# A change to a kernel

A Trainium2 kernel in raw Bass. Each change is traced through the code before it is run; then its result is given, and at the end why.

## The inputs

From the reference program:

~~~python
D_MODEL = 1024
BATCH = 1
SEQ = 256
DEPTH = 2
CHUNK = 64
N_META = 16
CONV_WIDTH = 31
POOL_WINDOWS = (2, 4, 8, 16)
N_POOL_GROUPS = len(POOL_WINDOWS)
POOL_GROUP = D_MODEL // N_POOL_GROUPS
D_FF = 2816
N_EXPERTS = 8
TOP_K = 2
D_FF_EXPERT = 3584
N_MIX_A = (DEPTH + 1) // 2
N_MIX_B = DEPTH // 2
N_DENSE = (DEPTH + 1) // 2
N_MOE = DEPTH // 2
RMS_EPS = 1e-6
LN_EPS = 1e-5
DEPTH_2 = 1
HEAD_DIM = 64
NSA_HEADS = 8
NSA_KV_GROUPS = 2
NSA_HPG = NSA_HEADS // NSA_KV_GROUPS
NSA_WIDTH = NSA_HEADS * HEAD_DIM
NSA_KV_WIDTH = NSA_KV_GROUPS * HEAD_DIM
CMP_LEN = 32
CMP_STRIDE = 16
CMP_HIDDEN = 2 * HEAD_DIM
SLC_BLOCK = 64
SLC_TOPN = 16
WINDOW = 512
MOBA_HEADS = 8
MOBA_WIDTH = MOBA_HEADS * HEAD_DIM
MOBA_BLOCK = 256
MOBA_TOPK = 3
TOTAL_HEADS = NSA_HEADS + MOBA_HEADS
Q_CHUNK = 32
COL_WIDTHS = (NSA_WIDTH, 6 * NSA_KV_WIDTH, 3 * NSA_HEADS, NSA_WIDTH, 3 * MOBA_WIDTH, MOBA_WIDTH, 2 * D_MODEL)
DEPTH_3 = 1
LRU_W = 256
LRU_BLOCKS = 4
LRU_BLOCK_W = LRU_W // LRU_BLOCKS
def setup_inputs(seed=0):
    out = dict(first_inputs(seed))
    for name, value in second_inputs(seed + 1).items():
        if name != "x":
            out[name + "_2"] = value
    for name, value in third_inputs(seed + 2).items():
        if name != "x":
            out[name + "_3"] = value
    return out
def setup_inputs(seed=0):
    import zlib
    import numpy as np
    out = dict(_drawn_inputs(seed))
    spreads = {}
    factors = {'cmp_pe_k_2': 8.0,
     'norm_mix_g_3': 5.151,
     'lru_ba_3': 26.22,
     'lru_bx_3': 8.0,
     'mlstm_ig_b_3': 64.0,
     'norm_ffn_g_3': 5.549,
     'final_norm_g_3': 7.673}
    for name, (base, spread) in spreads.items():
        noise = np.random.default_rng([zlib.crc32(name.encode()), seed]).standard_normal(out[name].shape)
        drawn = base * np.exp(spread * noise) if base else spread * noise
        out[name] = __import__('jax').numpy.asarray(drawn.astype(out[name].dtype))
    for name, factor in factors.items():
        out[name] = (out[name] * factor).astype(out[name].dtype)
    return out
~~~

## The kernel

This version passes the check below. Parts that the changes do not touch are left out, as marked.

~~~python
from contextlib import ExitStack
import numpy as np
import concourse.bass as bass
from concourse import mybir
F32 = mybir.dt.float32
U32 = mybir.dt.uint32
I32 = mybir.dt.int32
ALU = mybir.AluOpType
ACT = mybir.ActivationFunctionType
AX = mybir.AxisListType
P = 128
D = 1024
KD = D // P
META = 16
SEQ = 256
T0 = META + SEQ
CONVW = 31
FF = 2816
KF = FF // P
E_FF = 3584
KE = E_FF // P
NE = 8
CAP = 80
MAX_ITEMS = NE + 2 * SEQ // CAP
WIDE = 256
CH = 12
RING = 7
PE_TAPS = 16
NEG = -1.0e30
EPS = 1e-6
LN_EPS = 1e-5
CMP_N = 15
VECS = [
# ... lines 34 to 40 left out
VOFF = {}
NV = 0
# ... lines 43 to 45 left out
STAGES = [
# ... lines 47 to 51 left out
BOFF = {}
NBLK = 0
# ... lines 54 to 57 left out
MOE_BLK = KE * KD + 4 * KE
MOE_CH = MOE_BLK // CH
assert MOE_BLK % CH == 0 and MOE_CH % RING == 0
C_MOE = BOFF["moe"] // CH
C_POST = C_MOE + NE * MOE_CH
AHEAD = RING - 1
N_POST = -(-(-(-NBLK // CH) - C_POST - AHEAD) // RING) * RING + AHEAD
NCH = C_POST + N_POST
def nsa_slope(g, p):
    return float(np.float32(2.0 ** (-8.0 * (2 * (4 * g + p) + 1) / 16)))
def moba_slope(h):
    return float(np.float32(2.0 ** (-8.0 * (2 * h + 2) / 16)))
def program(nc, w_stream, vec_in, h_in, out):
    with ExitStack() as ctx:
        def sb(name, shape, dt=F32):
            return ctx.enter_context(nc.sbuf_tensor(name, shape, dt))
        def sem(name):
            return ctx.enter_context(nc.semaphore(name))
        ps = ctx.enter_context(nc.psum_tensor("ps", [P, 8, 512], F32))
# ... lines 77 to 88 left out
        ident = sb("ident", [P, P])
# ... lines 90 to 100 left out
        iota_cap = sb("iota_cap", [P, CAP])
        iota16 = sb("iota16", [P, 16])
        def vcol(name, j=0, n=1, rows=P):
            return vec[0:rows, VOFF[name] + j:VOFF[name] + j + n]
# ... lines 105 to 111 left out
        x_tok = big[:, 2560:2560 + 2 * D].rearrange("p (t d) -> p t d", t=2)
        x_item = big[:, 4608:4608 + KD * CAP].rearrange("p (k c) -> p k c", k=KD)
        y_item = big[:, 5248:5248 + KD * CAP].rearrange("p (k c) -> p k c", k=KD)
        hid_item = big[:, 0:KE * CAP].rearrange("p (k c) -> p k c", k=KE)
        y_tok = big[:, 5888:5888 + D]
        pick = big[:, 6912:6912 + 2 * CAP].rearrange("p (t c) -> p t c", t=2)
        pick2 = big[:, 7072:7072 + 2 * CAP].rearrange("p (t c) -> p t c", t=2)
        wpick = big[:, 7232:7232 + 2 * CAP].rearrange("p (t c) -> p t c", t=2)
        wpick2 = big[:, 7392:7392 + 2 * CAP].rearrange("p (t c) -> p t c", t=2)
        w_row = big[:, 7552:7552 + SEQ]
# ... lines 122 to 133 left out
        gap = small[:, 48:64].rearrange("p (t e) -> p t e", t=2)
# ... lines 135 to 142 left out
        at12 = small[:, 248:252]
# ... lines 144 to 171 left out
        S = {}
# ... lines 173 to 202 left out
        QA, KC, VC, KS, KW, ZA, QB, KB, ZB, MG = 0, 4, 5, 6, 7, 8, 12, 16, 20, 24
# ... lines 204 to 206 left out
        def taken(taker, stage, p):
            return S[f"{stage}_{taker[p]}"], taker[:p + 1].count(taker[p])
        @block.sync
        def _(sp):
            def slot(c):
                return ring[:, c % RING, :]
# ... lines 213 to 247 left out
        def _(pe):
# ... lines 249 to 251 left out
            def claim(b):
                if b in bank_owner:
                    pe.wait_ge(*bank_owner.pop(b))
            def block_of(b):
                c = b // CH
                first = c != at_chunk[0]
                if first:
# ... lines 259 to 262 left out
                    elif c < C_POST + AHEAD:
                        pe.wait_ge(moe_landed[c % RING], items[0] * (16 * (MOE_CH // RING)) + 16)
                    else:
                        pe.wait_ge(post_landed[c % RING], 16 * ((c - C_POST - AHEAD) // RING + 1))
                return ring[:, c % RING, (b % CH) * WIDE:(b % CH + 1) * WIDE], first
            def begun(first, mm):
                if first:
                    mm.then_inc(pre_begun if at_chunk[0] < C_MOE else post_begun, 1)
            def pair(b0, kt, src, t, bank, done, inputs=None):
                claim(bank)
                claim(bank + 1)
                for k in range(kt):
# ... lines 275 to 277 left out
                    for half in range(2):
# ... lines 279 to 282 left out
                        if k == kt - 1:
                            mm.then_inc(done, 1)
            def token_pair(b0, src, bank, done):
                claim(bank)
                claim(bank + 1)
                for k in range(KD):
                    w, first = block_of(b0 + k)
                    for t in range(2):
                        mm = pe.matmul(ps[:, bank + t, 0:WIDE], src[:, k, t * P:(t + 1) * P], w,
                                       start=(k == 0), stop=(k == KD - 1))
                        if t == 0:
                            begun(first, mm)
                        if k == KD - 1:
                            mm.then_inc(done, 1)
            def sum_squares(i, t):
                for k in range(KD):
                    pe.wait_ge(S["sq_ready"], 8 * i + k + 1)
                    mm = pe.matmul(ps[:, 7, 0:t], ones[:, 0:P], sq[:, k, 0:t], start=(k == 0), stop=(k == KD - 1))
                mm.then_inc(S["sum_done"], 1)
            def after_norm(i):
                return lambda k: pe.wait_ge(S["normed"], 8 * i + k + 1)
            pe.wait_ge(S["consts_ready"], 1)
            pe.wait_ge(S["vec_landed"], 16)
            sum_squares(0, T0)
            def conv_tile(j):
                pe.wait_ge(S["glu_done"], j + 1)
                pe.wait_ge(S["diag_ready"], PE_TAPS * (j + 1))
                claim(6)
                for tap in range(PE_TAPS):
                    mm = pe.matmul(ps[:, 6, 0:T0], diag[:, j % 2, tap, :], conv_u[:, j, tap:tap + T0],
                                   start=(tap == 0), stop=(tap == PE_TAPS - 1))
                mm.then_inc(S["conv_done"], 1)
                bank_owner[6] = (S["conv_ready"], j + 1)
            for j in range(8):
                b = 2 * (j % 3)
                pair(BOFF["pw1"] + j * KD, KD, lambda k: hn[:, k, :], T0, b, S["pw1_done"],
                     after_norm(0) if j == 0 else None)
                bank_owner[b] = (S["glu_done"], j + 1)
# ... lines 321 to 329 left out
            for j in range(4):
                b = 2 * (j % 3)
                pair(BOFF["pw2"] + j * KD, KD, lambda k: sq[:, k, :], T0, b, S["pw2_done"],
                     (lambda k: pe.wait_ge(S["ln_silu"], k + 1)) if j == 0 else None)
                bank_owner[b] = (S["h1_ready"], 2 * j + 1)
                bank_owner[b + 1] = (S["h1_ready"], 2 * j + 2)
            def ffn(n, norm_i, t, hidden, b_in, b_out):
                sum_squares(norm_i, t)
                for p in range(KF):
                    b = 2 * (p % 3)
                    pair(b_in + p * KD, KD, lambda k: hn[:, k, 0:t], t, b, S["ffn_gu"],
                         after_norm(norm_i) if p == 0 else None)
                    bank_owner[b] = (S["ffn_sig"], n * KF + p + 1)
                    bank_owner[b + 1] = (S["ffn_hid"], n * KF + p + 1)
                for j in range(4):
                    b = 2 * (j % 3)
                    pair(b_out + j * KF, KF, lambda k: hidden[:, k, 0:t], t, b, S["ffn_down"],
                         (lambda k: pe.wait_ge(S["ffn_hid"], n * KF + k + 1)) if j == 0 else None)
                    bank_owner[b] = (S["ffn_out"], 8 * n + 2 * j + 1)
                    bank_owner[b + 1] = (S["ffn_out"], 8 * n + 2 * j + 2)
            ffn(0, 2, T0, hid0, BOFF["ffn0_in"], BOFF["ffn0_out"])
            sum_squares(3, T0)
            for g in range(4):
                b = 2 * (g % 3)
                pe.wait_ge(S["pooled"], g + 1)
                pair(BOFF["pool"] + 2 * g, 2, lambda k: sq256[:, 2 * g + k, :], SEQ, b, S["pool_done"])
                bank_owner[b] = (S["x_ready"], 2 * g + 1)
                bank_owner[b + 1] = (S["x_ready"], 2 * g + 2)
# ... lines 358 to 364 left out
            pe.wait_ge(S["chosen"], 1)
            pe.matmul(ps[:, 6, 16:24], upto[:, :], hot[:, 0, :], start=True, stop=True)
            pe.matmul(ps[:, 6, 24:32], ones[:, 0:P], hot[:, 0, :], start=True, stop=False)
            pe.matmul(ps[:, 6, 24:32], upto[:, :], hot[:, 1, :], start=False, stop=True)
            pe.matmul(ps[:, 6, 32:40], ones[:, 0:P], hot[:, 0, :], start=True, stop=False)
            pe.matmul(ps[:, 6, 32:40], ones[:, 0:P], hot[:, 1, :], start=False, stop=True)\
              .then_inc(S["ranks_done"], 1)
            pe.wait_ge(S["x_ready"], 8)
            for t in range(2):
                for k in range(KD):
                    mm = pe.transpose(ps[:, 2 * t + k // 4, (k % 4) * P:(k % 4 + 1) * P],
                                      hn[:, k, t * P:(t + 1) * P], ident[:, :])
                mm.then_inc(S["xt_done"], 1)
            bank_owner.clear()
            pe.wait_ge(S["xt_ready"], 2)
            assert at_chunk[0] == C_MOE - 1
            pe.wait_ge(S["table_ready"], 1)
            items.append(pe.value_load(table[0:1, 16:17], min_val=NE, max_val=MAX_ITEMS))
            with pe.Fori(0, items[0]) as i:
                blk = [0, -1]
                def moe_block():
                    b, blk[0] = blk[0], blk[0] + 1
                    c = b // CH
                    first = c != blk[1]
                    blk[1] = c
                    s = (C_MOE + c) % RING
                    if first:
                        pe.wait_ge(moe_landed[s], i * (16 * (MOE_CH // RING)) + 16 * (c // RING + 1))
                    return ring[:, s, (b % CH) * WIDE:(b % CH + 1) * WIDE], first
                def moe_pair(kt, src, bank, done):
                    for k in range(kt):
                        w, first = moe_block()
                        for half in range(2):
                            mm = pe.matmul(ps[:, bank + half, 0:CAP], w[:, half * P:half * P + P], src[:, k, :],
                                           start=(k == 0), stop=(k == kt - 1))
                            if half == 0 and first:
                                mm.then_inc(moe_begun, 1)
                            if k == kt - 1:
                                mm.then_inc(done, 1)
                pe.wait_ge(S["picks_ready"], i + 1)
                pe.wait_ge(S["moe_out"], i * 4 + 1)
                for k in range(KD):
                    for t in range(2):
                        mm = pe.matmul(ps[:, k // 4, (k % 4) * CAP:(k % 4 + 1) * CAP],
                                       x_tok[:, t, k * P:(k + 1) * P], pick[:, t, :], start=(t == 0), stop=(t == 1))
                mm.then_inc(S["pick_done"], 1)
                for t in range(2):
                    mm = pe.transpose(ps[0:CAP, 2, t * P:(t + 1) * P], wpick[:, t, :], ident[:, :])
                mm.then_inc(S["wt_done"], 1)
                pe.wait_ge(S["pick_ready"], i + 1)
                for p in range(KE):
                    if p == 1:
                        pe.wait_ge(S["wt_ready"], i + 1)
                    if p >= 3:
                        pe.wait_ge(S["moe_sig"], i * KE + (p - 2))
                        pe.wait_ge(S["moe_hid"], i * KE + (p - 2))
                    moe_pair(KD, x_item, 2 * (p % 3), S["moe_gu"])
                pe.wait_ge(S["moe_hid"], i * KE + KE)
                for j in range(4):
                    if j == 3:
                        pe.wait_ge(S["moe_y"], i * 4 + 1)
                    moe_pair(KE, hid_item, 2 * (j % 3), S["moe_down"])
                for j in range(4):
                    pe.wait_ge(S["moe_y"], i * 4 + (j + 1))
                    for k in (2 * j, 2 * j + 1):
                        mm = pe.transpose(ps[0:CAP, 6 + k // 4, (k % 4) * P:(k % 4 + 1) * P], y_item[:, k, :],
                                          ident[:, :])
                    if j % 2:
                        mm.then_inc(S["moe_yt_done"], 1)
                for k in range(KD):
                    if k % 4 == 0:
                        pe.wait_ge(S["moe_yt"], i * 2 + (k // 4 + 1))
                    mm = pe.matmul(ps[:, k // 2, (k % 2) * SEQ:(k % 2 + 1) * SEQ], y_tok[0:CAP, k * P:(k + 1) * P],
                                   w_row[0:CAP, :], start=True, stop=True)
                    if k % 2:
                        mm.then_inc(S["moe_sum"], 1)
            at_chunk[0] = C_POST - 1
            pe.wait_ge(S["moe_all"], 1)
            sum_squares(5, SEQ)
            sum_squares(6, SEQ)
            for p in range(23):
                b = 2 * (p % 3)
                if p < 20:
                    pair(BOFF["w_in2"] + p * KD, KD, lambda k: hn256[:, k, :], SEQ, b, S["in2_done"],
                         after_norm(6) if p == 0 else None)
                else:
                    token_pair(BOFF["w_in2"] + p * KD, hn256, b, S["in2_done"])
                bank_owner[b] = bank_owner[b + 1] = taken(taker2, "in2", p)
            for t in range(2):
                for k in range(KD):
                    mm = pe.matmul(ps[:, 6, t * 24:(t + 1) * 24], hn256[:, k, t * P:(t + 1) * P],
                                   vcol("w_gates", k * 24, 24), start=(k == 0), stop=(k == KD - 1))
            mm.then_inc(S["gl_done"], 1)
            pe.wait_ge(S["in2_act"], taker2.count("act"))
            pe.wait_ge(S["in2_dve"], taker2.count("dve"))
            bank_owner.clear()
            for kv in range(2):
                src = proj[:, KC + kv, :]
                pe_off = VOFF["pev" if kv else "pek"]
                for l in range(32):
                    w, first = block_of(BOFF["cmp"] + 16 * kv + l // 2)
                    for g in range(2):
                        lo = 64 * g
                        lw = w[lo:lo + 64, (l % 2) * P:(l % 2) * P + P]
                        mm = pe.matmul(ps[:, 2 * kv + g, 0:CMP_N], lw,
                                       src[lo:lo + 64, l:l + 16 * (CMP_N - 1) + 1:16],
                                       start=(l == 0), stop=(l == 31))
                        begun(g == 0 and l % 2 == 0 and first, mm)
# ... lines 473 to 475 left out
            for kv in range(2):
                pe.wait_ge(S["cmp_h_ready"], 2 * kv + 2)
                for g in range(2):
                    hidc = cmp_h[:, 2 * kv + g, 0:CMP_N]
                    if kv == 0:
                        mm = pe.matmul(ps[64 * g:64 * g + 64, 6, 64:64 + CMP_N], vcol("w2k", 0, 64), hidc,
                                       start=True, stop=True)
                    else:
                        mm = pe.matmul(ps[0:CMP_N, 7, 64 * g:64 * g + 64], hidc, vcol("w2v", 0, 64),
                                       start=True, stop=True)
            mm.then_inc(S["cmp_kv_done"], 1)
            pe.wait_ge(S["cmp_kv_ready"], 2)
            pe.wait_ge(S["gates_ready"], 1)
            def scores(s):
# ... lines 490 to 493 left out
                for p in range(4):
                    bank = 2 * (s % 2) + p % 2
                    if kind == "nsa":
                        lo = 64 * g
# ... lines 498 to 500 left out
                    else:
# ... lines 502 to 504 left out
                        key = proj[lo:lo + 64, KB + hd // 2, 0:n]
                    mm = pe.matmul(ps[:, bank, (p // 2) * 256:(p // 2) * 256 + n], q, key, start=True, stop=True)
                mm.then_inc(S["score_done"], 1)
            def turn(s):
                j, kind, i, g, br = subs[s]
                pe.wait_ge(S["prob_ready"], s + 1)
                for kt in range(turns[s]):
                    u = turns_before[s] + kt
                    if u >= 2:
                        pe.wait_ge(S["turned"], u - 1)
                    for p in range(4):
                        if br == "cmp":
                            mm = pe.transpose(ps[0:CMP_N, 4 + u % 2, p * P:(p + 1) * P],
                                              soft[:, s % 2, p, 0:CMP_N], ident[:, :])
                        else:
                            mm = pe.transpose(ps[:, 4 + u % 2, p * P:(p + 1) * P],
# ... lines 521 to 640 left out
            for hd in range(4):
                lo = 64 * (hd % 2)
                pe.wait_ge(S["ml_p"], hd + 1)
                for bank, lws in ((6, (v3[:, 0, 64 * hd:64 * hd + 64], v3[:, 1, 64 * hd:64 * hd + 64])),
                                  (7, (ones[:, 0:64], ones[:, 0:64]))):
                    o = ps[lo:lo + 64, bank, (hd // 2) * SEQ:(hd // 2 + 1) * SEQ]
                    pe.matmul(o, lws[0], sb_w[:, hd, 0:SEQ], start=True, stop=False)
                    mm = pe.matmul(o[:, P:SEQ], lws[1], sb_w[:, hd, SEQ:3 * P], start=False, stop=True)
            mm.then_inc(S["ml_nd_done"], 1)
            pe.wait_ge(S["lru_in"], 1)
# ... lines 651 to 663 left out
            for j in range(4):
                b = 2 * (j % 3)
                pair(BOFF["w_o3"] + j * KD, KD, lambda k: hn256[:, k, :], SEQ, b, S["wo3_done"])
                bank_owner[b] = (S["x3_ready"], 2 * j + 1)
                bank_owner[b + 1] = (S["x3_ready"], 2 * j + 2)
# ... lines 669 to 673 left out
        def _(act):
            steps = [0]
            def step(ins):
                steps[0] += 1
                ins.then_inc(S["act_step"], 1)
                act.wait_ge(S["act_step"], steps[0])
            def norm(i, src, t, ready):
                for k in range(KD):
                    ready(k)
                    act.activation(sq[:, k, 0:t], src[:, k, 0:t], ACT.Square).then_inc(S["sq_ready"], 1)
                act.wait_ge(S["var_ready"], i + 1)
                act.activation(var[:, 0:t], var[:, 0:t], ACT.Sqrt).then_inc(S["std_ready"], 1)
            act.dma_start(h[:, :, :], h_in).then_inc(S["h_landed"], 16)
            act.dma_start(vec[:, :], vec_in).then_inc(S["vec_landed"], 16)
            act.wait_ge(S["h_landed"], 16)
            norm(0, h, T0, lambda k: None)
            act.wait_ge(S["vec_landed"], 16)
            for j in range(8):
# ... lines 692 to 694 left out
                act.activation(gate_sb[:, j % 2, :], ps[:, 2 * (j % 3) + 1, 0:T0], ACT.Sigmoid,
                               bias=vcol("b_pw1", 8 + j)).then_inc(S["glu_sig"], 1)
            norm(1, conv_y, T0, lambda k: act.wait_ge(S["xc_ready"], k + 1))
            for k in range(KD):
                act.wait_ge(S["normed"], 8 * 1 + k + 1)
                act.activation(sq[:, k, :], conv_y[:, k, :], ACT.Silu, bias=vcol("ln_b", k)).then_inc(S["ln_silu"], 1)
            norm(2, h, T0, lambda k: act.wait_ge(S["h1_ready"], max(k + 1, 8)))
            def ffn(n, t):
                for p in range(KF):
                    act.wait_ge(S["ffn_gu"], n * 2 * KF + 2 * p + 2)
                    if p >= 2:
                        act.wait_ge(S["ffn_hid"], n * KF + p - 1)
                    act.activation(gate_sb[:, p % 2, 0:t], ps[:, 2 * (p % 3), 0:t], ACT.Silu).then_inc(S["ffn_sig"], 1)
            ffn(0, T0)
            norm(3, h, T0, lambda k: act.wait_ge(S["ffn_out"], k + 1))
            norm(4, x, SEQ, lambda k: act.wait_ge(S["x_ready"], 8))
            act.wait_ge(S["gap_ready"], 1)
            act.activation(gap[:, :, 1:2], gap[:, :, 0:1], ACT.Exp).then_inc(S["gap_exp"], 1)
            for t in range(2):
                act.wait_ge(S["xt_done"], t + 1)
                act.activation(x_tok[:, t, :].rearrange("p (b c) -> p b c", b=2), ps[:, 2 * t:2 * t + 2, :], ACT.Copy)\
                   .then_inc(S["xt_ready"], 1)
            act.wait_ge(S["table_ready"], 1)
            items = act.value_load(table[0:1, 16:17], min_val=NE, max_val=MAX_ITEMS)
            with act.Fori(0, items) as i:
                act.wait_ge(S["wt_done"], i + 1)
                act.activation(w_row[0:CAP, :], ps[0:CAP, 2, 0:SEQ], ACT.Copy).then_inc(S["wt_ready"], 1)
                for p in range(KE):
                    act.wait_ge(S["moe_gu"], i * (2 * KE) + (2 * p + 2))
                    if p >= 2:
                        act.wait_ge(S["moe_hid"], i * KE + (p - 1))
                    act.activation(gate_sb[:, p % 2, 0:CAP], ps[:, 2 * (p % 3), 0:CAP], ACT.Silu)\
                       .then_inc(S["moe_sig"], 1)
                for j in range(4):
                    act.wait_ge(S["moe_down"], i * 8 + (2 * j + 2))
                    b = 2 * (j % 3)
                    act.activation(y_item[:, 2 * j:2 * j + 2, :], ps[:, b:b + 2, 0:CAP], ACT.Copy)\
                       .then_inc(S["moe_y"], 1)
            norm(5, x, SEQ, lambda k: act.wait_ge(S["moe_all"], 1))
            norm(6, x, SEQ, lambda k: act.wait_ge(S["normed"], 8 * 5 + k + 1))
            for p in range(20):
                if taker2[p] != "act":
                    continue
                act.wait_ge(S["in2_done"], 2 * p + 2)
                b = 2 * (p % 3)
                act.activation(proj[:, 2 * p:2 * p + 2, :], ps[:, b:b + 2, 0:SEQ],
                               ACT.Silu if 2 * p < MG else ACT.Sigmoid).then_inc(S["in2_act"], 1)
            act.wait_ge(S["gl_done"], 1)
            act.activation(gates, ps[:, 6, 0:48], ACT.Sigmoid).then_inc(S["gates_ready"], 1)
            act.wait_ge(S["cmp_pe_ready"], 1)
            for kv in range(2):
                act.wait_ge(S["cmp_pe_ready"], kv + 1)
                for g in range(2):
                    act.activation(cmp_h[:, 2 * kv + g, 0:CMP_N], ps[:, 2 * kv + g, 0:CMP_N], ACT.Silu,
                                   bias=cmp_pe[:, kv:kv + 1]).then_inc(S["cmp_h_ready"], 1)
            def exps(s):
                j, kind, i, g, br = subs[s]
                act.wait_ge(S["s_ready"], s + 1)
                n = CMP_N if br == "cmp" else (i + 1) * P
                for p in range(4):
                    ins = act.activation(soft[:, s % 2, p, 0:n], soft[:, s % 2, p, 0:n], ACT.Exp,
                                         bias=stats[:, s % 2, 1, p:p + 1], accum_out=stats[:, s % 2, 2, p:p + 1])
                ins.then_inc(S["exp_ready"], 1)
            def copies(s):
                j, kind, i, g, br = subs[s]
                for kt in range(turns[s]):
                    u = turns_before[s] + kt
                    act.wait_ge(S["turn_done"], u + 1)
                    if j >= 1:
                        act.wait_ge(S["pv_done"], j)
                    rows_n = CMP_N if br == "cmp" else P
                    act.activation(probT[0:rows_n, prob_slot[br] + kt, :], ps[0:rows_n, 4 + u % 2, :], ACT.Copy)\
                       .then_inc(S["turned"], 1)
            exps(0)
            for s in range(len(subs)):
                if s + 1 < len(subs):
                    exps(s + 1)
                copies(s)
            norm(7, zo, SEQ, lambda k: act.wait_ge(S["wo2_ready"], k + 1))
            norm(8, x, SEQ, lambda k: act.wait_ge(S["normed"], 8 * 7 + k + 1))
            for p in range(19):
                if taker3[p] != "act":
# ... lines 777 to 818 left out
            act.activation(lru_t[:, 0, :, :], ps[:, 7, :].rearrange("p (k t) -> p k t", k=2), ACT.Abs)\
               .then_inc(S["fl_ready"], 1)
            norm(9, x, SEQ, lambda k: act.wait_ge(S["x3_ready"], k + 1))
            ffn(1, SEQ)
            norm(10, x, SEQ, lambda k: act.wait_ge(S["ffn_out"], 8 + k + 1))
        @block.vector
        def _(dve):
            steps = [0]
            def step(ins):
                steps[0] += 1
                ins.then_inc(S["dve_step"], 1)
                dve.wait_ge(S["dve_step"], steps[0])
            def inverse_root(i, t, eps):
                dve.wait_ge(S["sum_done"], i + 1)
                dve.tensor_scalar(var[:, 0:t], ps[:, 7, 0:t], 1.0 / D, eps, ALU.mult, ALU.add)\
                   .then_inc(S["var_ready"], 1)
                dve.wait_ge(S["std_ready"], i + 1)
                step(dve.reciprocal(rstd[:, 0:t], var[:, 0:t]))
            def norm(i, src, dst, gain, t, eps=EPS):
                inverse_root(i, t, eps)
                for k in range(KD):
                    dve.scalar_tensor_tensor(out=dst[:, k, 0:t], in0=src[:, k, 0:t], scalar=vcol(gain, k),
                                             in1=rstd[:, 0:t], op0=ALU.mult, op1=ALU.mult).then_inc(S["normed"], 1)
# ... lines 842 to 877 left out
            def ffn(n, norm_i, res, gain, t, hidden):
                norm(norm_i, res, hn, gain, t)
                for p in range(KF):
                    dve.wait_ge(S["ffn_sig"], n * KF + p + 1)
                    dve.tensor_tensor(hidden[:, p, 0:t], ps[:, 2 * (p % 3) + 1, 0:t], gate_sb[:, p % 2, 0:t],
                                      ALU.mult).then_inc(S["ffn_hid"], 1)
                for m in range(KD):
                    dve.wait_ge(S["ffn_down"], 8 * n + m + 1)
                    b = 2 * (m // 2 % 3) + m % 2
                    dve.tensor_tensor(res[:, m, 0:t], ps[:, b, 0:t], res[:, m, 0:t], ALU.add)\
                       .then_inc(S["ffn_out"], 1)
# ... lines 889 to 891 left out
            for g in range(4):
                src, width, at = hn[:, 2 * g:2 * g + 2, :], 1, 0
                if g:
                    dve.wait_ge(S["pooled"], g)
                for dst in (pool_a, pool_b, pool_a, pool_b)[:g + 1]:
                    at += width
                    step(dve.tensor_tensor(dst[:, :, at:T0], src[:, :, at:T0], src[:, :, at - width:T0 - width],
                                           ALU.add))
                    src, width = dst, 2 * width
                dve.scalar_tensor_tensor(out=sq256[:, 2 * g:2 * g + 2, :], in0=src[:, :, META:T0],
                                         scalar=1.0 / width, in1=hn[:, 2 * g:2 * g + 2, META:T0],
                                         op0=ALU.mult, op1=ALU.subtract).then_inc(S["pooled"], 1)
# ... lines 904 to 911 left out
            for t in range(2):
                step(dve.max(top[:, t, :], logit[:, t, :]))
                step(dve.max_index(idx_u[:, t, :], top[:, t, :], logit[:, t, :]))
            step(dve.tensor_copy(top_i, idx_u[:, :, :]))
            dve.tensor_tensor(gap[:, :, 0:1], top[:, :, 1:2], top[:, :, 0:1], ALU.subtract)\
               .then_inc(S["gap_ready"], 1)
            dve.wait_ge(S["gap_exp"], 1)
            step(dve.tensor_scalar(gap[:, :, 2:3], gap[:, :, 1:2], 1.0, None, ALU.add))
            step(dve.reciprocal(gap[:, :, 3:4], gap[:, :, 2:3]))
            step(dve.tensor_tensor(gap[:, :, 4:5], gap[:, :, 3:4], gap[:, :, 1:2], ALU.mult))
            for t in range(2):
                dve.tensor_scalar(hot1[:, t, :], iota16[:, 0:NE], top_i[:, t, 0:1], None, ALU.is_equal)
                step(dve.tensor_scalar(hot2[:, t, :], iota16[:, 0:NE], top_i[:, t, 1:2], None, ALU.is_equal))
            dve.tensor_tensor(hot, hot1, hot2, ALU.add).then_inc(S["chosen"], 1)
            dve.wait_ge(S["ranks_done"], 1)
            count = small[:, 252:260]
            step(dve.tensor_copy(count, ps[:, 6, 32:40]))
            step(dve.tensor_scalar(over, count, float(CAP), 1.0, ALU.is_gt, ALU.add))
            for n in range(2, -(-SEQ // CAP)):
                step(dve.scalar_tensor_tensor(out=over, in0=count, scalar=float(n * CAP), in1=over,
                                              op0=ALU.is_gt, op1=ALU.add))
            step(dve.tensor_tensor_scan(ends, ones[:, 0:NE], over, 0.0, ALU.mult, ALU.add))
            step(dve.tensor_scalar(owner, iota16[:, :], ends[:, 0:1], None, ALU.is_ge))
            for e in range(1, NE):
                step(dve.scalar_tensor_tensor(out=owner, in0=iota16[:, :], scalar=ends[:, e:e + 1], in1=owner,
                                              op0=ALU.is_ge, op1=ALU.add))
            step(dve.tensor_copy(table[:, 0:16], owner))
            dve.tensor_copy(table[:, 16:17], ends[:, NE - 1:NE]).then_inc(S["table_ready"], 1)
            step(dve.tensor_tensor(begins, ends, over, ALU.subtract))
            step(dve.tensor_scalar(begins, begins, float(CAP), -1.0, ALU.mult, ALU.add))
            for t in range(2):
                ins = dve.tensor_tensor(place[:, t, :], ps[:, 6, 16 + 8 * t:24 + 8 * t], begins, ALU.add)
            step(ins)
            step(dve.tensor_tensor(hot1, hot1, place, ALU.mult))
            step(dve.tensor_tensor(hot2, hot2, place, ALU.mult))
            dve.tensor_reduce(at12[:, 0:2], hot1, AX.X, ALU.add)
            step(dve.tensor_reduce(at12[:, 2:4], hot2, AX.X, ALU.add))
            def picks():
                for t in range(2):
                    dve.tensor_scalar(pick2[:, t, :], iota_cap[:, :], at12[:, 2 + t:3 + t], None, ALU.is_equal)
                    dve.tensor_scalar(pick[:, t, :], iota_cap[:, :], at12[:, t:t + 1], None, ALU.is_equal)
                    dve.tensor_scalar(wpick2[:, t, :], iota_cap[:, :], at12[:, 2 + t:3 + t], gap[:, t, 4:5],
                                      ALU.is_equal, ALU.mult)
                    ins = dve.tensor_scalar(wpick[:, t, :], iota_cap[:, :], at12[:, t:t + 1], gap[:, t, 3:4],
                                            ALU.is_equal, ALU.mult)
                return ins
            def pick_sums():
                dve.tensor_tensor(pick, pick, pick2, ALU.add)
                return dve.tensor_tensor(wpick, wpick, wpick2, ALU.add)
            step(picks())
            pick_sums().then_inc(S["picks_ready"], 1)
            dve.memset(gap[:, :, 5:6], 0.0).then_inc(S["moe_out"], 1)
            items = dve.value_load(table[0:1, 16:17], min_val=NE, max_val=MAX_ITEMS)
            with dve.Fori(0, items) as i:
                dve.wait_ge(S["pick_done"], i + 1)
                dve.tensor_copy(x_item.rearrange("p (b k) c -> p b (k c)", b=2), ps[:, 0:2, 0:4 * CAP])\
                   .then_inc(S["pick_ready"], 1)
                dve.wait_ge(S["wt_done"], i + 1)
                dve.tensor_scalar(at12, at12, -float(CAP), None, ALU.add).then_inc(S["at_moved"], 1)
                dve.wait_ge(S["at_moved"], i + 1)
                picks().then_inc(S["picks_made"], 1)
                dve.wait_ge(S["picks_made"], i + 1)
                pick_sums().then_inc(S["picks_ready"], 1)
                for p in range(KE):
                    dve.wait_ge(S["moe_sig"], i * KE + (p + 1))
                    dve.tensor_tensor(hid_item[:, p, :], ps[:, 2 * (p % 3) + 1, 0:CAP], gate_sb[:, p % 2, 0:CAP],
                                      ALU.mult).then_inc(S["moe_hid"], 1)
                for n in range(2):
                    dve.wait_ge(S["moe_yt_done"], i * 2 + (n + 1))
                    dve.tensor_copy(y_tok[0:CAP, n * 512:(n + 1) * 512], ps[0:CAP, 6 + n, :]).then_inc(S["moe_yt"], 1)
                for n in range(4):
                    dve.wait_ge(S["moe_sum"], i * 4 + (n + 1))
                    dve.tensor_tensor(x[:, 2 * n:2 * n + 2, :], ps[:, n, :].rearrange("p (k t) -> p k t", k=2),
                                      x[:, 2 * n:2 * n + 2, :], ALU.add).then_inc(S["moe_out"], 1)
            dve.wait_ge(S["moe_out"], items * 4 + 1)
            dve.memset(gap[:, :, 5:6], 0.0).then_inc(S["moe_all"], 1)
            norm(5, x, x, "final_g", SEQ)
            norm(6, x, hn, "pre_g", SEQ)
            for p in range(23):
                if taker2[p] != "dve":
                    continue
                dve.wait_ge(S["in2_done"], 2 * p + 2)
                b = 2 * (p % 3)
                if p >= 20:
                    c = p - 20
                    ins = dve.tensor_copy(vtok[:, :, c * WIDE:(c + 1) * WIDE], ps[:, b:b + 2, 0:SEQ])
                elif QA <= 2 * p < KC or QB <= 2 * p < KB:
                    ins = dve.tensor_scalar(proj[:, 2 * p:2 * p + 2, :], ps[:, b:b + 2, 0:SEQ], 0.125, None, ALU.mult)
                else:
                    ins = dve.tensor_copy(proj[:, 2 * p:2 * p + 2, :], ps[:, b:b + 2, 0:SEQ])
                ins.then_inc(S["in2_dve"], 1)
            for kv in range(2):
                dve.wait_ge(S["cmp_h_done"], kv + 1)
# ... lines 1005 to 1009 left out
            def biased(s):
# ... lines 1011 to 1021 left out
                step(ins)
                step(dve.tensor_reduce(stats[:, s % 2, 0, :], soft[:, s % 2, :, 0:n], AX.X, ALU.max))
                dve.tensor_scalar(stats[:, s % 2, 1, :], stats[:, s % 2, 0, :], -1.0, 1.0e20, ALU.mult, ALU.min)\
                   .then_inc(S["s_ready"], 1)
            def scaled(s):
                j, kind, i, g, br = subs[s]
                dve.wait_ge(S["exp_ready"], s + 1)
                n = CMP_N if br == "cmp" else (i + 1) * P
                step(dve.tensor_scalar(stats[:, s % 2, 3, :], stats[:, s % 2, 2, :], 1.0e-30, None, ALU.max))
                step(dve.reciprocal(stats[:, s % 2, 3, :], stats[:, s % 2, 3, :]))
                if kind == "nsa":
# ... lines 1033 to 1083 left out
            def take3(p):
                dve.wait_ge(S["in3_done"], 2 * p + 2)
                b = 2 * (p % 3)
                if p >= 19:
                    ins = dve.tensor_copy(v3[:, :, (p - 19) * WIDE:(p - 18) * WIDE], ps[:, b:b + 2, 0:SEQ])
                elif 2 * p < L_G:
                    ins = dve.tensor_copy(cin[:, 2 * p:2 * p + 2, 3:3 + SEQ], ps[:, b:b + 2, 0:SEQ])
                elif 2 * p == S_Q:
                    ins = dve.tensor_scalar(proj[:, 2 * p:2 * p + 2, :], ps[:, b:b + 2, 0:SEQ], 0.125, None, ALU.mult)
                else:
                    ins = dve.tensor_copy(proj[:, 2 * p:2 * p + 2, :], ps[:, b:b + 2, 0:SEQ])
                ins.then_inc(S["in3_dve"], 1)
            def conv3(tiles, dst, done):
                for tap in range(4):
                    for n, j in enumerate(tiles):
# ... lines 1099 to 1105 left out
                    if tap < 3:
                        step(ins)
                ins.then_inc(done, 1)
            for p in (0, 1, 2, 5, 6):
                take3(p)
# ... lines 1111 to 1163 left out
            for hd in range(4):
                dve.wait_ge(S["sb_ln"], hd + 1)
                dve.scalar_tensor_tensor(out=sb_lk[:, hd, :], in0=zs[:, hd, :], scalar=0.0, in1=sb_lk[:, hd, :],
                                         op0=ALU.max, op1=ALU.add).then_inc(S["sb_lk"], 1)
            for hd in range(4):
                dve.wait_ge(S["sb_r_done"], hd + 1)
# ... lines 1170 to 1209 left out
        def _(pool):
            steps = [0]
            def step(ins):
                steps[0] += 1
                ins.then_inc(S["pool_step"], 1)
                pool.wait_ge(S["pool_step"], steps[0])
# ... lines 1216 to 1243 left out
            pool.iota(iota16[:, :], pattern=[[1, 16]], base=0, channel_multiplier=0,
                      allow_small_or_imprecise_dtypes=True).then_inc(S["consts_ready"], 1)
            pool.wait_ge(S["vec_landed"], 16)
            for j in range(8):
# ... lines 1248 to 1262 left out
    def blocks(w):
        k, n = w.shape
        return w.reshape(k // P, P, n // WIDE, WIDE).transpose(2, 0, 1, 3).reshape(-1, P, WIDE)
    def beside(a, b):
        k, n = a.shape
        return np.stack([a.reshape(k, n // P, P), b.reshape(k, n // P, P)], 2).reshape(k, 2 * n)
    def by_group(w, axis):
        s = w.shape
        if axis == 1:
            return w.reshape(s[0], 2, 4, 64).transpose(0, 2, 1, 3).reshape(s)
        return w.reshape(2, 4, 64, s[1]).transpose(1, 0, 2, 3).reshape(s)
    def interleave(ws):
        bs = [blocks(w).reshape(4, -1, P, WIDE) for w in ws]
        return np.concatenate(bs, 1).reshape(-1, P, WIDE)
# ... lines 1277 to 1309 left out
        done = 0
# ... lines 1311 to 1322 left out
    def cols(v):
        return v.reshape(-1, P).T
    def taps(w):
        return w.reshape(w.shape[0], -1, P).transpose(2, 1, 0).reshape(P, -1)
    def tall(v):
        o = np.zeros((P, v.shape[1]), np.float32)
        o[:v.shape[0]] = v
        return o
    def rows(w):
        return w.reshape(-1, P, w.shape[1]).transpose(1, 0, 2).reshape(P, -1)
    def twice(v):
        return np.concatenate([v, v], 0)
# ... lines 1335 to 1355 left out
def kernel(**inputs):
    import concourse.bacc as _bacc
    from concourse.bass_utils import run_bass_kernel_spmd as _run
    arrays = _kernel_arrays(inputs)
    nc = _bacc.Bacc("TRN2", target_bir_lowering=False, num_devices=1)
    aps = [nc.dram_tensor(n, v.shape, F32, kind="ExternalInput").ap() for n, v in arrays.items()]
    out = nc.dram_tensor("out", (P, KD, SEQ), F32, kind="ExternalOutput").ap()
    program(nc, *aps, out)
    r = _run(nc, [arrays], core_ids=[0])
    got = np.asarray(r.results[0]["out"])
    return np.ascontiguousarray(got.transpose(2, 1, 0).reshape(1, SEQ, D))
~~~

## The check

Each version is built for the chip and then run in the instruction-level simulator with its race detector on. The run must end, and the outputs must be finite and agree with the reference within bounds. A version can fail by a data race, a semaphore race, a deadlock, NaN or inf, wrong values, a read of memory that it has not written, or a refusal by the build. The simulator fills memory that was never written with NaN and refuses most reads of bytes that still belong to an earlier tile.

## Change 1, to the kernel above

~~~diff
--- before.py
+++ after.py
@@ -380,6 +380,25 @@
             assert at_chunk[0] == C_MOE - 1
             pe.wait_ge(S["table_ready"], 1)
             items.append(pe.value_load(table[0:1, 16:17], min_val=NE, max_val=MAX_ITEMS))
+            def pick_tokens():
+                for k in range(KD):
+                    for t in range(2):
+                        mm = pe.matmul(ps[:, 6 + k // 4, (k % 4) * CAP:(k % 4 + 1) * CAP],
+                                       x_tok[:, t, k * P:(k + 1) * P], pick[:, t, :], start=(t == 0), stop=(t == 1))
+                mm.then_inc(S["pick_done"], 1)
+            def turn_outputs():
+                for k in range(KD):
+                    mm = pe.transpose(ps[0:CAP, 6 + k // 4, (k % 4) * P:(k % 4 + 1) * P], y_item[:, k, :], ident[:, :])
+                    if k % 4 == 3:
+                        mm.then_inc(S["moe_yt_done"], 1)
+            def sum_outputs(n):
+                for k in range(4 * n, 4 * n + 4):
+                    mm = pe.matmul(ps[:, 6 + k % 4 // 2, (k % 2) * SEQ:(k % 2 + 1) * SEQ],
+                                   y_tok[0:CAP, k * P:(k + 1) * P], w_row[0:CAP, :], start=True, stop=True)
+                    if k % 2:
+                        mm.then_inc(S["moe_sum"], 1)
+            pe.wait_ge(S["picks_ready"], 1)
+            pick_tokens()
             with pe.Fori(0, items[0]) as i:
                 blk = [0, -1]
                 def moe_block():
@@ -391,8 +410,10 @@
                     if first:
                         pe.wait_ge(moe_landed[s], i * (16 * (MOE_CH // RING)) + 16 * (c // RING + 1))
                     return ring[:, s, (b % CH) * WIDE:(b % CH + 1) * WIDE], first
-                def moe_pair(kt, src, bank, done):
+                def moe_pair(kt, src, bank, done, inputs=None):
                     for k in range(kt):
+                        if inputs is not None:
+                            inputs(k)
                         w, first = moe_block()
                         for half in range(2):
                             mm = pe.matmul(ps[:, bank + half, 0:CAP], w[:, half * P:half * P + P], src[:, k, :],
@@ -401,44 +422,43 @@
                                 mm.then_inc(moe_begun, 1)
                             if k == kt - 1:
                                 mm.then_inc(done, 1)
-                pe.wait_ge(S["picks_ready"], i + 1)
-                pe.wait_ge(S["moe_out"], i * 4 + 1)
-                for k in range(KD):
-                    for t in range(2):
-                        mm = pe.matmul(ps[:, k // 4, (k % 4) * CAP:(k % 4 + 1) * CAP],
-                                       x_tok[:, t, k * P:(k + 1) * P], pick[:, t, :], start=(t == 0), stop=(t == 1))
-                mm.then_inc(S["pick_done"], 1)
-                for t in range(2):
-                    mm = pe.transpose(ps[0:CAP, 2, t * P:(t + 1) * P], wpick[:, t, :], ident[:, :])
-                mm.then_inc(S["wt_done"], 1)
-                pe.wait_ge(S["pick_ready"], i + 1)
                 for p in range(KE):
+                    if p < 2:
+                        pe.wait_ge(S["moe_y"], i * 4 + (3 + p))
+                    elif p >= 3:
+                        pe.wait_ge(S["moe_sig"], i * KE + (p - 2))
+                        pe.wait_ge(S["moe_hid"], i * KE + (p - 2))
+                    if p == 0:
+                        pe.wait_ge(S["pick_ready"], i + 1)
+                    moe_pair(KD, x_item, 2 * (p % 3), S["moe_gu"])
                     if p == 1:
                         pe.wait_ge(S["wt_ready"], i + 1)
-                    if p >= 3:
-                        pe.wait_ge(S["moe_sig"], i * KE + (p - 2))
-                        pe.wait_ge(S["moe_hid"], i * KE + (p - 2))
-                    moe_pair(KD, x_item, 2 * (p % 3), S["moe_gu"])
-                pe.wait_ge(S["moe_hid"], i * KE + KE)
+                        turn_outputs()
+                    if p == 4:
+                        pe.wait_ge(S["moe_yt"], i * 2 + 2)
+                        sum_outputs(0)
+                    if p == 9:
+                        pe.wait_ge(S["moe_out"], i * 4 + 2)
+                        sum_outputs(1)
+                pe.wait_ge(S["picks_ready"], i + 2)
+                pe.wait_ge(S["moe_out"], i * 4 + 4)
+                pick_tokens()
+                for t in range(2):
+                    mm = pe.transpose(ps[0:CAP, 6 + t, 384:512], wpick[:, t, :], ident[:, :])
+                mm.then_inc(S["wt_done"], 1)
                 for j in range(4):
                     if j == 3:
-                        pe.wait_ge(S["moe_y"], i * 4 + 1)
-                    moe_pair(KE, hid_item, 2 * (j % 3), S["moe_down"])
-                for j in range(4):
-                    pe.wait_ge(S["moe_y"], i * 4 + (j + 1))
-                    for k in (2 * j, 2 * j + 1):
-                        mm = pe.transpose(ps[0:CAP, 6 + k // 4, (k % 4) * P:(k % 4 + 1) * P], y_item[:, k, :],
-                                          ident[:, :])
-                    if j % 2:
-                        mm.then_inc(S["moe_yt_done"], 1)
-                for k in range(KD):
-                    if k % 4 == 0:
-                        pe.wait_ge(S["moe_yt"], i * 2 + (k // 4 + 1))
-                    mm = pe.matmul(ps[:, k // 2, (k % 2) * SEQ:(k % 2 + 1) * SEQ], y_tok[0:CAP, k * P:(k + 1) * P],
-                                   w_row[0:CAP, :], start=True, stop=True)
-                    if k % 2:
-                        mm.then_inc(S["moe_sum"], 1)
+                        pe.wait_ge(S["moe_y"], i * 4 + 5)
+                    moe_pair(KE, hid_item, 2 * ((j + 1) % 3), S["moe_down"],
+                             (lambda k: pe.wait_ge(S["moe_hid"], i * KE + max(k + 1, KE - 2))) if j == 0 else None)
             at_chunk[0] = C_POST - 1
+            pe.wait_ge(S["moe_y"], items[0] * 4 + 4)
+            pe.wait_ge(S["wt_ready"], items[0] + 1)
+            turn_outputs()
+            pe.wait_ge(S["moe_yt"], items[0] * 2 + 2)
+            sum_outputs(0)
+            pe.wait_ge(S["moe_out"], items[0] * 4 + 2)
+            sum_outputs(1)
             pe.wait_ge(S["moe_all"], 1)
             sum_squares(5, SEQ)
             sum_squares(6, SEQ)
@@ -717,17 +737,18 @@
             act.wait_ge(S["table_ready"], 1)
             items = act.value_load(table[0:1, 16:17], min_val=NE, max_val=MAX_ITEMS)
             with act.Fori(0, items) as i:
-                act.wait_ge(S["wt_done"], i + 1)
-                act.activation(w_row[0:CAP, :], ps[0:CAP, 2, 0:SEQ], ACT.Copy).then_inc(S["wt_ready"], 1)
                 for p in range(KE):
                     act.wait_ge(S["moe_gu"], i * (2 * KE) + (2 * p + 2))
                     if p >= 2:
                         act.wait_ge(S["moe_hid"], i * KE + (p - 1))
                     act.activation(gate_sb[:, p % 2, 0:CAP], ps[:, 2 * (p % 3), 0:CAP], ACT.Silu)\
                        .then_inc(S["moe_sig"], 1)
+                act.wait_ge(S["wt_done"], i + 1)
+                act.activation(w_row[0:CAP, :].rearrange("p (t c) -> p t c", t=2), ps[0:CAP, 6:8, 384:512], ACT.Copy)\
+                   .then_inc(S["wt_ready"], 1)
                 for j in range(4):
                     act.wait_ge(S["moe_down"], i * 8 + (2 * j + 2))
-                    b = 2 * (j % 3)
+                    b = 2 * ((j + 1) % 3)
                     act.activation(y_item[:, 2 * j:2 * j + 2, :], ps[:, b:b + 2, 0:CAP], ACT.Copy)\
                        .then_inc(S["moe_y"], 1)
             norm(5, x, SEQ, lambda k: act.wait_ge(S["moe_all"], 1))
@@ -946,44 +967,63 @@
             step(dve.tensor_tensor(hot2, hot2, place, ALU.mult))
             dve.tensor_reduce(at12[:, 0:2], hot1, AX.X, ALU.add)
             step(dve.tensor_reduce(at12[:, 2:4], hot2, AX.X, ALU.add))
-            def picks():
+            def picks(to, to2, weigh):
                 for t in range(2):
-                    dve.tensor_scalar(pick2[:, t, :], iota_cap[:, :], at12[:, 2 + t:3 + t], None, ALU.is_equal)
-                    dve.tensor_scalar(pick[:, t, :], iota_cap[:, :], at12[:, t:t + 1], None, ALU.is_equal)
-                    dve.tensor_scalar(wpick2[:, t, :], iota_cap[:, :], at12[:, 2 + t:3 + t], gap[:, t, 4:5],
-                                      ALU.is_equal, ALU.mult)
-                    ins = dve.tensor_scalar(wpick[:, t, :], iota_cap[:, :], at12[:, t:t + 1], gap[:, t, 3:4],
-                                            ALU.is_equal, ALU.mult)
+                    if weigh:
+                        dve.tensor_scalar(to2[:, t, :], iota_cap[:, :], at12[:, 2 + t:3 + t], gap[:, t, 4:5],
+                                          ALU.is_equal, ALU.mult)
+                        ins = dve.tensor_scalar(to[:, t, :], iota_cap[:, :], at12[:, t:t + 1], gap[:, t, 3:4],
+                                                ALU.is_equal, ALU.mult)
+                    else:
+                        dve.tensor_scalar(to2[:, t, :], iota_cap[:, :], at12[:, 2 + t:3 + t], None, ALU.is_equal)
+                        ins = dve.tensor_scalar(to[:, t, :], iota_cap[:, :], at12[:, t:t + 1], None, ALU.is_equal)
                 return ins
-            def pick_sums():
-                dve.tensor_tensor(pick, pick, pick2, ALU.add)
-                return dve.tensor_tensor(wpick, wpick, wpick2, ALU.add)
-            step(picks())
-            pick_sums().then_inc(S["picks_ready"], 1)
-            dve.memset(gap[:, :, 5:6], 0.0).then_inc(S["moe_out"], 1)
+            def take_item():
+                dve.tensor_copy(x_item.rearrange("p (b k) c -> p b (k c)", b=2), ps[:, 6:8, 0:4 * CAP])\
+                   .then_inc(S["pick_ready"], 1)
+            step(picks(pick, pick2, False))
+            dve.tensor_tensor(pick, pick, pick2, ALU.add).then_inc(S["picks_ready"], 1)
+            for n in range(4):
+                dve.memset(y_item[:, 2 * n:2 * n + 2, :], 0.0).then_inc(S["moe_y"], 1)
+            dve.memset(w_row[0:CAP, :], 0.0).then_inc(S["wt_ready"], 1)
+            dve.wait_ge(S["pick_done"], 1)
+            take_item()
             items = dve.value_load(table[0:1, 16:17], min_val=NE, max_val=MAX_ITEMS)
+            def take_turned(n, value):
+                dve.wait_ge(S["moe_yt_done"], value)
+                dve.tensor_copy(y_tok[0:CAP, n * 512:(n + 1) * 512], ps[0:CAP, 6 + n, :]).then_inc(S["moe_yt"], 1)
+            def take_sum(n, value):
+                dve.wait_ge(S["moe_sum"], value)
+                dve.tensor_tensor(x[:, 2 * n:2 * n + 2, :], ps[:, 6 + n % 2, :].rearrange("p (k t) -> p k t", k=2),
+                                  x[:, 2 * n:2 * n + 2, :], ALU.add).then_inc(S["moe_out"], 1)
             with dve.Fori(0, items) as i:
-                dve.wait_ge(S["pick_done"], i + 1)
-                dve.tensor_copy(x_item.rearrange("p (b k) c -> p b (k c)", b=2), ps[:, 0:2, 0:4 * CAP])\
-                   .then_inc(S["pick_ready"], 1)
-                dve.wait_ge(S["wt_done"], i + 1)
+                dve.wait_ge(S["wt_ready"], i + 1)
+                picks(wpick, wpick2, True).then_inc(S["picks_made"], 1)
+                dve.wait_ge(S["picks_made"], i * 2 + 1)
+                dve.tensor_tensor(wpick, wpick, wpick2, ALU.add)
                 dve.tensor_scalar(at12, at12, -float(CAP), None, ALU.add).then_inc(S["at_moved"], 1)
                 dve.wait_ge(S["at_moved"], i + 1)
-                picks().then_inc(S["picks_made"], 1)
-                dve.wait_ge(S["picks_made"], i + 1)
-                pick_sums().then_inc(S["picks_ready"], 1)
+                picks(pick, pick2, False).then_inc(S["picks_made"], 1)
+                dve.wait_ge(S["picks_made"], i * 2 + 2)
+                dve.tensor_tensor(pick, pick, pick2, ALU.add).then_inc(S["picks_ready"], 1)
                 for p in range(KE):
                     dve.wait_ge(S["moe_sig"], i * KE + (p + 1))
                     dve.tensor_tensor(hid_item[:, p, :], ps[:, 2 * (p % 3) + 1, 0:CAP], gate_sb[:, p % 2, 0:CAP],
                                       ALU.mult).then_inc(S["moe_hid"], 1)
-                for n in range(2):
-                    dve.wait_ge(S["moe_yt_done"], i * 2 + (n + 1))
-                    dve.tensor_copy(y_tok[0:CAP, n * 512:(n + 1) * 512], ps[0:CAP, 6 + n, :]).then_inc(S["moe_yt"], 1)
-                for n in range(4):
-                    dve.wait_ge(S["moe_sum"], i * 4 + (n + 1))
-                    dve.tensor_tensor(x[:, 2 * n:2 * n + 2, :], ps[:, n, :].rearrange("p (k t) -> p k t", k=2),
-                                      x[:, 2 * n:2 * n + 2, :], ALU.add).then_inc(S["moe_out"], 1)
-            dve.wait_ge(S["moe_out"], items * 4 + 1)
+                    if p == 2:
+                        take_turned(0, i * 2 + 1)
+                        take_turned(1, i * 2 + 2)
+                    if p in (5, 6):
+                        take_sum(p - 5, i * 4 + (p - 4))
+                    if p in (10, 11):
+                        take_sum(p - 8, i * 4 + (p - 7))
+                dve.wait_ge(S["pick_done"], i + 2)
+                take_item()
+            take_turned(0, items * 2 + 1)
+            take_turned(1, items * 2 + 2)
+            for n in range(4):
+                take_sum(n, items * 4 + (n + 1))
+            dve.wait_ge(S["moe_out"], items * 4 + 4)
             dve.memset(gap[:, :, 5:6], 0.0).then_inc(S["moe_all"], 1)
             norm(5, x, x, "final_g", SEQ)
             norm(6, x, hn, "pre_g", SEQ)
~~~

### Trace

1. The diff, in order.
 - PE gets `pick_tokens` (banks 6-7, columns 0:320), `turn_outputs` (rows 0:80 of banks 6-7, columns 0:512) and `sum_outputs` (banks 6-7). One `pick_tokens` runs before the loop.
 - `moe_pair` gets an `inputs` hook.
 - The PE loop now turns and sums the previous item's outputs inside trip i, then picks the next item, transposes `wpick` into columns 384:512 of banks 6-7, and does the down projection on banks 2, 4, 0, 2. An epilogue finishes the last item.
 - ACT reads the weights after the 28 Silus, from banks 6-7, and takes down results from the new banks.
 - DVE splits `picks`, seeds `y_item` and `w_row`, moves the turned copies and sums inside the p loop, ends each trip with `take_item`, and adds an epilogue.
 - Semaphores: `picks_ready`, `pick_done`, `pick_ready`, `picks_made`, `wt_done`, `wt_ready`, `moe_y`, `moe_yt_done`, `moe_yt`, `moe_sum`, `moe_out`.

2. Seeds: who writes `y_item` and `w_row` before trip 0 reads them? DVE does four memsets of `y_item`, each `moe_y` +1, then one of `w_row[0:CAP]`, `wt_ready` +1. PE in trip 0 waits `moe_y` >= 3 and 4, then `wt_ready` >= 1, before `turn_outputs`. All 8 k-tiles are zeroed, so trip 0 adds zero. Columns 5248:5888 and 7552:7808 of `big` are distinct from `x_item`, `y_tok` and the picks. Closed.

3. Can different increments meet one wait on `moe_y` or `wt_ready`? ACT's first `moe_y` needs `moe_down` from trip 0, which PE issues after passing `moe_y` >= 4. ACT's first `wt_ready` needs `wt_done`, issued after PE passed `wt_ready` >= 1. DVE's increments all precede ACT's, so the counts have one meaning.

4. Gate/up and down banks, with KE = 28.
 - Down j uses 2, 4, 0, 2. Bank 2 was last used by p = 25, whose `moe_hid` is 26 in the trip; the hook waits `max(k + 1, KE - 2)` = 26 at k = 0. By k = 27 it has waited for 28, which covers p = 26 (bank 4) and p = 27 (bank 0).
 - j = 3 reuses bank 2 and waits `i * 4 + 5`, the first ACT copy of this trip.
 - Next trip, p = 0 (bank 0) waits for copy 3 and p = 1 (bank 2) for copy 4; p = 2 (bank 4) is covered by them. `hid_item[:, k, :]` is waited for tile by tile. Closed.

5. Does the interleave deadlock? Trip 0: PE turns after p = 1. DVE after p = 2 waits `moe_yt_done` 1 and 2, already due. PE after p = 4 waits `moe_yt` 2, given by DVE after p = 2, which needs only PE's p = 2. DVE after p = 5 and 6 takes `moe_sum` 1 and 2. PE after p = 9 waits `moe_out` 2, given after p = 6, and p = 9 itself already needed `moe_hid` 7. DVE after p = 10 and 11 takes sums 3 and 4, giving `moe_out` 4, which PE awaits before the next pick. Each later trip adds 2, 4 and 4 to these counts. The epilogue values items*2+2, items*4+2 and items*4+4 match. No cycle.

6. Pick buffers. DVE `picks_made` rises by 2 per trip, matching `i * 2 + 1` and `i * 2 + 2`. `at12` moves after the weight picks finish and before the pick for item i+1, so `w_row` and `y_item` belong to the same item. `wpick` is rewritten only after `wt_ready` i+1, which follows PE's transposes. `pick` is rewritten after `pick_done` i+1. `x_item` is rewritten after `pick_done` i+2, by when PE's gate matmuls have completed; the Trainium skill's TensorE page has matmuls completing in program order. Closed.

7. Operands. ACT reads `ps[0:CAP, 6:8, 384:512]`, shape 80 x 2 x 128, into `w_row` split the same way. The pick copy reads 2 x 320 fp32 columns into 640. PSUM is read by ACT and DVE only, which is legal. `turn_outputs` puts 4 x 128 columns in each bank, exactly 512.

8. Do the weight transposes share banks with a reader? PE issues `mm.then_inc(S["pick_done"], 1)`, then at once transposes into `ps[0:CAP, 6 + t, 384:512]`. DVE, after `pick_done` i+2, reads `ps[:, 6:8, 0:4 * CAP]`. Bytes are disjoint (0:320 against 384:512), but the bank and quadrants 0-2 are the same, and no PE wait on `pick_ready` stands between. ACT then reads the same banks after `wt_done`, also unordered with DVE's copy. The Trainium skill's PSUM page says that two engines at once on one bank and quadrant collide whatever the columns, reads against reads included. The old version kept these in banks 0-1 and bank 2. This conflict is open in every trip.

9. Within the loop, is `take_item` finished before `turn_outputs` overwrites columns 0:320? PE at p = 0 has `pe.wait_ge(S["pick_ready"], i + 1)`. The pre-loop copy gives 1, and the copy ending trip i-1 gives i+1. So inside the loop that overwrite is ordered.

10. Does the epilogue have the same guard? The last trip, i = items-1, runs `pick_tokens`, and DVE reads banks 6-7 in `take_item`, raising `pick_ready` to items+1. PE's epilogue has
 `pe.wait_ge(S["moe_y"], items[0] * 4 + 4)` and `pe.wait_ge(S["wt_ready"], items[0] + 1)`, then `turn_outputs()` writes `ps[0:CAP, 6 + k // 4, ...]`. Neither names `pick_ready`.

11. Is the order implied through another engine? `moe_y` comes from ACT, which waited on `moe_down`. The down matmuls waited at most for `moe_hid` items*28, which DVE raises at p = 27, before it issues `take_item`. `wt_ready` comes from ACT after `wt_done`, which PE raises without waiting on the copy. ACT waits on no DVE increment later than `moe_hid`. DVE's next increments, `moe_yt`, are waited on only after `turn_outputs`. So no chain leads from the copy's completion to the overwrite. The same bytes, rows 0:80 and columns 0:320 of banks 6 and 7, are read by DVE and written by PE unordered. The copied item is never used, so values would survive, but the accesses remain a race even though 224 down matmuls usually separate them in time.

12. Remaining places. The first `pick_tokens` follows `picks_ready` 1, which DVE raises after its reads of bank 6 for the ranks. `sum_outputs(0)` follows both `moe_yt` copies, and `sum_outputs(1)` follows `moe_out` +2. `sum_squares(5, SEQ)` on bank 7 follows `moe_all`, which comes after DVE's last sum. All ordered.

13. Weighing: the counts, seeds and values hold, and nothing hangs. Two faults stand, both on banks 6-7: the shared-bank overlap of the weight transposes and ACT's copy with DVE's `take_item`, met already at the end of the first trip, and the unguarded overwrite in the epilogue, which lacks an ordering on every schedule. Both point to a report of unordered PSUM accesses. The doubt is whether the detector reports disjoint columns of a bank, and whether it flags accesses that lie far apart in time.

Verdict before the run: it fails with a data race (chance of passing: 10 in 100).

### Result

The version failed with a data race.

~~~text
PsumBankConflict: PSUM bank conflict (core 0): DVE READ(ps) and the earlier PE WRITE(ps) both use PSUM bank 6, partitions 0-31, and nothing orders them: the earlier instruction is PE instruction #1446 and engine DVE is only synchronized with PE instructions through #1445.
Prior Instruction I-2415 :  PE Matmult out=[dt.float32@ps_set+3456:[[4096, 80], [1, 128]]] in=[dt.float32@ident_set:[[128, 128], [1, 128]], dt.float32@big_set+7232:[[12032, 128], [1, 80]]] start_tensor_calc=True stop_tensor_calc=True is_transpose=True tile_size=(128, 128) tile_position=(0, 0) 
Current Instruction I-6810 : DVE TensorCopy wait:S[pick_done]>=R[DVE_tmp_6807] out=[dt.float32@big_set+4608:[[12032, 128], [1, 640]]] in=[dt.float32@ps_set+3072:[[4096, 128], [512, 2], [1, 320]]]  update:S[pick_ready]++1
~~~

## Trying a fix

Step 8 found this fault. The earlier PE write, I-2415, is the `wpick` transpose into `ps_set+3456`, bank 6 column 384; DVE's I-6810 is `take_item`, synchronized through #1445 while the transpose is #1446. Steps 10 and 11 name the epilogue's share.

~~~diff
--- before.py
+++ after.py
@@ -444,4 +444,5 @@
                 pe.wait_ge(S["moe_out"], i * 4 + 4)
                 pick_tokens()
+                pe.wait_ge(S["pick_ready"], i + 2)
                 for t in range(2):
                     mm = pe.transpose(ps[0:CAP, 6 + t, 384:512], wpick[:, t, :], ident[:, :])
~~~

The pre-loop copy and the one ending trip i raise `pick_ready` to i + 2, so the transposes, ACT's read after `wt_done` and the epilogue's `turn_outputs` all follow DVE's copy. DVE reaches that copy on `moe_hid` and `pick_done` work already issued, so no cycle arises. What remains is a second fault that the early stop hid; the other counts and bank handoffs recount cleanly, so passing is likely. Chance of passing: 88 in 100.

The patched version passed the check.

The run in the simulator found no second fault behind the early stop. The added wait cures the reported fault, but it gives up an overlap the change added. DVE copies after all 28 `moe_hid` increments, so the down projection, queued behind the wait, can no longer start at `KE - 2`, and the hook's waits no longer hold anything back.

## Why change 1 failed

The rule is per bank and quadrant, not per byte: the message speaks of bank and partitions. In the kernel before the change the picks sat in banks 0-1 and the weights in bank 2, and that separation protected them.

A chip would be exposed too: the Trainium skill's PSUM page measured the collision at disjoint columns, with error status 1004 and mostly wrong data for the reader. No chip was run, and how often the timing would overlap was not measured.

The trace in hindsight. Step 8 decided it and names the reported pair.

The result settles one doubt of step 13: the detector does report disjoint columns of one bank. Whether it flags accesses far apart in time stays open, since the message gives no times.

Two further faults were named and not run to a report: ACT's copy against DVE's, in step 8, and the epilogue's `turn_outputs` against the last `take_item`, in steps 10 and 11. The patched version has neither. PE waits for `pick_ready` at i + 2 before it issues the transposes that raise `wt_done`, on which ACT's read waits. In the last trip that wait is for items + 1, and the epilogue comes later in PE's own order.

To carry over. When a change moves results that several engines write or read into the same PSUM banks, check order per bank and quadrant, not per column. In particular, look at what PE issues into the bank right after the increment that releases the reader.
